# A change to a kernel

A Trainium2 kernel in raw Bass. Each change is traced through the code before it is run; then its result is given, and at the end why.

## The inputs

From the reference program:

~~~python
D_MODEL = 1024
BATCH = 1
SEQ = 256
DEPTH = 1
DEC_BATCH = 8
DEC_SEQ = 1
PAST_LEN = 1024
PAGE_SIZE = 128
SSM_EXPAND = 2
D_INNER = SSM_EXPAND * D_MODEL
SSM_HEAD_DIM = 64
SSM_HEADS = D_INNER // SSM_HEAD_DIM
SSM_GROUPS = 4
SSM_HEADS_PER_GROUP = SSM_HEADS // SSM_GROUPS
D_STATE = 128
CONV_WIDTH = 4
CONV_DIM = D_INNER + 2 * SSM_GROUPS * D_STATE
SSD_CHUNK = 128
ATTN_HEAD_DIM = 64
HEADS_PER_DIL_GROUP = 4
DIL_GROUPS = ((128, 1), (512, 4), (2048, 16))
N_ATTN_HEADS = HEADS_PER_DIL_GROUP * len(DIL_GROUPS)
ATTN_WIDTH = N_ATTN_HEADS * ATTN_HEAD_DIM
ATTN_OUT_WIDTH = HEADS_PER_DIL_GROUP * ATTN_HEAD_DIM
PROJ_SIZES = (D_INNER, CONV_DIM, SSM_HEADS, ATTN_WIDTH, ATTN_WIDTH, ATTN_WIDTH, D_MODEL, D_MODEL)
D_IN_PROJ = D_INNER + CONV_DIM + SSM_HEADS + 3 * ATTN_WIDTH + 2 * D_MODEL
N_EXPERTS = 32
TOP_K = 4
D_FF = D_MODEL
SWIGLU_LIMIT = 7.0
SWIGLU_ALPHA = 1.702
MOE_BLOCK = 128
ALPHA = (2.0 * DEPTH) ** 0.25
BETA = (8.0 * DEPTH) ** -0.25
~~~

The reference program's inputs, by name, type and shape:

~~~text
x_prompt: float32 [1, 256, 1024]
x_sample: float32 [8, 1, 1024]
state_ssm: float32 [1, 8, 32, 64, 128]
state_conv: float32 [1, 8, 3, 3072]
cache_kv_w128: float32 [1, 8, 128, 2, 4, 64]
cache_kv_w512: float32 [1, 8, 512, 2, 4, 64]
cache_kv_w2048: float32 [1, 8, 2048, 2, 4, 64]
w_in: float32 [1, 1024, 9504]
conv_w: float32 [1, 4, 3072]
conv_b: float32 [1, 3072]
dt_bias: float32 [1, 32]
a_log: float32 [1, 32]
d_skip: float32 [1, 32]
ssm_norm_g: float32 [1, 2048]
w_out_ssm: float32 [1, 2048, 1024]
w_out_attn: float32 [1, 256, 1024]
w_out: float32 [1, 1024, 1024]
ln1_g: float32 [1, 1024]
ln1_b: float32 [1, 1024]
w_router: float32 [1, 1024, 32]
b_router: float32 [1, 32]
w_gate_up: float32 [1, 32, 1024, 2048]
b_gate_up: float32 [1, 32, 2048]
w_down: float32 [1, 32, 1024, 1024]
b_down: float32 [1, 32, 1024]
ln2_g: float32 [1, 1024]
ln2_b: float32 [1, 1024]
~~~

## The kernel

This version passes the check below. Parts that the changes do not touch are left out, as marked.

~~~python
from contextlib import ExitStack
import numpy as np
import concourse.bass as bass
from concourse import mybir
F32 = mybir.dt.float32
F32R = mybir.dt.float32r
I32 = mybir.dt.int32
U32 = mybir.dt.uint32
ALU = mybir.AluOpType
ACT = mybir.ActivationFunctionType
X = mybir.AxisListType.X
P = 128
D = 1024
KT = D // P
TP, TS = 256, 8
T = TP + TS
INNER, HEADS, HP, NST, GROUPS = 2048, 32, 64, 128, 4
HPG = HEADS // GROUPS
# ... lines 19 to 39 left out
CH = 2048
RING = 5
# ... lines 42 to 52 left out
def bc(ap, shape):
    return ap.broadcast_to(shape)
def build(nc, x_prompt, x_sample, state_ssm, state_conv, cache_kv_w128, cache_kv_w512, cache_kv_w2048, w_in,
# ... lines 56 to 64 left out
    def S(name):
        if name not in sems:
            sems[name] = keep.enter_context(nc.semaphore(name))
        return sems[name]
    class Chain:
        def __init__(self, eng, name):
            self.eng, self.sem, self.n = eng, S(name), 0
        def then(self, ins):
            self.n = self.n + 1
            ins.then_inc(self.sem, 1)
            self.eng.wait_ge(self.sem, self.n)
    with keep:
# ... lines 77 to 102 left out
        with ExitStack() as raw:
            wraw = sb(raw, "wraw", [P, RING, CH])
        with ExitStack() as raw:
            wlow = sb(raw, "wlow", [P, RING, CH], F32R)
        wnat = sb(keep, "wnat", [P, RING, CH])
# ... lines 108 to 120 left out
        SM, XB = 0, 912
        QK = XB + XT * T
        ZA = QK + QT * T
        SA = ZA + ZT * T
# ... lines 125 to 127 left out
        acum = place(SM, "acum", [HEADS, 2, P])
        hcol = place(SM + 256, "hcol", [HEADS, 8])
        dtok = place(SM + 264, "dtok", [P, 6, HEADS])
        feat = place(SM + 456, "feat", [P, 32])
        head4 = place(SM + 488, "head4", [HEADS, HEADS, 4])
        gn = place(SM + 864, "gn", [P, ZT])
        dec1 = place(SM + 880, "dec1", [P, HEADS])
# ... lines 135 to 144 left out
        wdt = place(QK + 1024, "wdt", [P, KT, HEADS])
        wdt_h = place(QK + 1280, "wdt_h", [P, KT, HEADS], F32R)
        wdt_l = place(QK + 1536, "wdt_l", [P, KT, HEADS], F32R)
# ... lines 148 to 150 left out
        dts = place(SA + 3072, "dts", [HEADS, 8, T])
# ... lines 152 to 154 left out
        acb = place(SA, "acb", [P, 3, HPG, P])
# ... lines 156 to 159 left out
        ctile = place(SA + 5632, "ctile", [P, HPG, P])
# ... lines 161 to 195 left out
        selfo = place(SM, "selfo", [TS, NH * DH])
        mix_hi = place(SA + 2176, "mix_hi", [P, 4, D], F32R)
        gates_hi = place(SA + 6272, "gates_hi", [P, KT // 2, TP], F32R)
        gates_lo = place(SA + (KT // 2) * T, "gates_lo", [P, KT // 2, T], F32R)
        keys_of = (keys01[:, 0], keys01[:, 1], keys2[:, :, :])
        vsel = (vsel0[:, :, :], vsel1[:, :, :], vsel2[:, :, :])
        own_rows = ident[:, :].rearrange("p (q r) -> p q r", r=QW)
        wmx = place(XX, "wmx", [P, 2, CH])
        wmh = place(XX + 2 * CH, "wmh", [P, 4, CH])
        lns = place(XX + 6 * CH, "lns", [QW + TS, 2, 512])
        bdn = place(XX + 6 * CH, "bdn", [P, D])[BLK:BLK + NE, :]
        moe = ExitStack()
        xres = sb(moe, "xres", [P, 3, D])
        lnp = sb(moe, "lnp", [P, 2, D])
        fifth_a = sb(moe, "fifth_a", [P, CH])
        sb(moe, "moe_gap", [P, QK - 6144 - D])
        x1 = sb(moe, "x1", [P, 3, D])
        lg = sb(moe, "lg", [P, 3, NE])
        wr = sb(moe, "wr", [P, KT, NE])
        br = sb(moe, "br", [P, NE])
        lncol = sb(moe, "lncol", [P, KT])
        bw = sb(moe, "bw", [P, NE])
        mx = sb(moe, "mx", [P, 3, 8])
        ix = sb(moe, "ix", [P, 3, 8], U32)
        ixf = sb(moe, "ixf", [P, 3, 8])
        gate = sb(moe, "gate", [P, 3, TOPK])
        gsum = sb(moe, "gsum", [P, 3])
        with ExitStack() as behind:
            hu = sb(behind, "hu", [P, 2, KT * QW])
        with ExitStack() as behind:
            ysamp = sb(behind, "ysamp", [QW + TS, 512])
        pick = sb(moe, "pick", [P, 3, TOPK, NE])
        pick2 = sb(moe, "pick2", [P, 3, TOPK, NE])
        mask = sb(moe, "mask", [P, 3, NE])
        gm = sb(moe, "gm", [P, 3, NE])
        fifth_b = sb(moe, "fifth_b", [P, CH])
        gmT = sb(moe, "gmT", [P, T])[BLK:BLK + NE, :]
        strict = sb(moe, "strict", [P, P])
        ecol = sb(moe, "ecol", [P, NE])
        with ExitStack() as behind:
            gtok = sb(behind, "gtok", [P, TP])
        limits = sb(moe, "limits", [P, TOPK, NE])
        above = sb(moe, "above", [P, TOPK, NE])
        spare64 = sb(moe, "spare64", [P, NE])
        first64 = sb(moe, "first64", [P, NE])
        fold = sb(moe, "fold", [P, NE])
        lpart = sb(moe, "lpart", [P, T])
        cnt = sb(moe, "cnt", [P, 4, NE])
        slot = sb(moe, "slot", [P, 3, NE])
        sl = sb(moe, "sl", [P, 3])
        sl0 = sb(moe, "sl0", [P, 3, 2])
        blkbase = sb(moe, "blkbase", [P, 1])
        ovc = sb(moe, "ovc", [1, MAX_OV, NE])
        tabf = sb(moe, "tabf", [1, MAX_BLK + 5])
        tab = sb(moe, "tab", [1, MAX_BLK + 5], I32)
        lnst = sb(moe, "lnst", [P, 3, 16])
        oneh = sb(moe, "oneh", [P, 3, BLK])
        ohg = sb(moe, "ohg", [P, 3, 2, BLK])
        gcol = sb(moe, "gcol", [P, 3])
        xst = sb(moe, "xst", [P, 2, KT, QW])
        bcur = sb(moe, "bcur", [P, 2 * KT])
        gsam = sb(moe, "gsam", [P, BLK])
        orow = sb(moe, "orow", [P, 512])
        sums = sb(moe, "sums", [TS, 8])
        oneh1 = sb(moe, "oneh1", [P, 3, BLK])
        spare = sb(moe, "spare", [P, 3, CH])
        x1T = [xres[:, t, 0:KT * r].rearrange("p (k i) -> p k i", k=KT) for t, r in ((0, P), (1, P), (2, TS))]
        part_cols = (slice(0, P), slice(P + TS, T), slice(P, P + TS))
        moe.close()
        hturn = place(0, "hturn", [P, 2 * 2 * KT * QW])
        hb = place(D, "hb", [P, 2 * 2 * KT * QW])
        orow_last = place(D, "orow_last", [P, 512])
        gtok_last = place(D + 512, "gtok_last", [P, TP])
        gsam_last = place(D + 512 + TP, "gsam_last", [P, BLK])
        sg = place(2 * D, "sg", [P, 2, KT * QW])
        hst = place(2 * D + 512, "hst", [P, KT, 2, QW])
        xst1 = orow.rearrange("p (h k r) -> p h k r", h=2, r=QW)
        hst_last = xst.rearrange("p h k r -> p (h k r)").rearrange("p (k h r) -> p k h r", h=2, r=QW)
        sb(keep, "arena", [P, ARENA])
# ... lines 275 to 288 stand in the diff
            if u < 4:
                return 2 * INNER + 256 * u
            if u < 12:
                return INNER + 256 * (u - 4)
            if u < 20:
                return 256 * (u - 12)
# ... lines 295 to 301 stand in the diff
            return 30 <= m < 58
        def lows_before(m):
            return sum(by_pool(i) == by_pool(m) for i in range(m + 1))
        MIX_ACT = ("w4", "w5", "g4", "w6", "g6", "w7")
        MIX_DVE = ("g4", "g6", "w4", "w5", "w6", "w7")
        def mix_high_ready(eng, what):
            eng.wait_ge(S("high_done"), NT + MIX_ACT.index(what) + 1)
        def mix_low_ready(eng, what):
            eng.wait_ge(S("low_done"), lows_before(NT - 1) + MIX_DVE.index(what) + 1)
        def mix_part(ring, k):
            return ring[:, native_slot(N_SSM + N_ATT + k // 2), (k % 2) * D:(k % 2 + 1) * D]
        def mix_high(k):
            return mix_hi[:, (3, 2, 0, 1)[k - 4], :]
        def moe_slot(m):
            return (whm[:, 0:2, :], wmh[:, 0:2, :], wmh[:, 2:4, :], wmx[:, :, :], None, wnat[:, 0:2, :], wnat[:, 2:4, :],
                    spare[:, 0:2, :], None)[m % PLACES]
        def in_halves(m):
            return m % PLACES in SPLIT_PLACES
        def moe_half(m, a_):
            if m % PLACES == SPLIT_PLACES[0]:
                return (fifth_a, fifth_b)[a_][:, :]
            if m % PLACES == SPLIT_PLACES[1]:
                return (wnat[:, 4, :], spare[:, 2, :])[a_]
            return moe_slot(m)[:, a_, :]
        def moe_sem(m):
            return S(f"moe_in{m % PLACES}")
        def moe_landed(eng, m, rep=0):
            parts = 2 if in_halves(m) else 1
            eng.wait_ge(moe_sem(m), 16 * parts * (m // PLACES + 1) + 16 * parts * rep)
        def first_chunk(b):
            return PAIR * b - 2
        def gate_up_done(eng, b):
            eng.wait_ge(S("chunk_used"), GU_CH if isinstance(b, int) and b == 0 else PAIR * b + 2)
        block = keep.enter_context(nc.Block())
        @block.sync
        def _(sp):
            def load(n, dst, src):
                sp.dma_start(dst, src).then_inc(S(f"raw_landed{n % RING}"), 16)
            def move_cache(n):
                b, part = divmod(n, 6)
                gi, i, of = (2, part, 4) if part < 4 else (5 - part, 0, 1)
                w = DIL[gi][0]
                row = 2 * HG * DH
                words = (w - 1) * row // of
                src = caches[gi][0, b].rearrange("w t h e -> (w t h e)")[row + i * words:row + (i + 1) * words]
                dst = sample_kv[gi][0, b].rearrange("w t h e -> (w t h e)")[i * words:(i + 1) * words]
                sp.dma_start(dst.rearrange("(p c) -> p c", p=P), src.rearrange("(p c) -> p c", p=P)).then_inc(
                    S("copies_out"), 16)
            sp.dma_start(x_tok[:, 0:2, :], x_prompt[0].rearrange("(t p) d -> p t d", p=P)).then_inc(S("x_in"), 16)
            sp.dma_start(x_tok[0:TS, 2, :], x_sample.rearrange("b s d -> (b s) d")).then_inc(S("x_in"), 16)
            pieces = iter(range(6 * TS))
            def decay_in(it):
# ... lines 354 to 361 stand in the diff
                return t.rearrange("f p b -> p f b")
            def by_head(t):
                return t.rearrange("f (s l) b -> (f s) (l b)", l=16)
            def state_in(b):
                if b >= HSN:
                    sp.wait_ge(S("hs_read"), b - HSN + 1)
                    sp.wait_ge(S(f"hs_out{b % HSN}"), 16 * (b // HSN))
                sp.dma_start(hs[:, b % HSN, :, :].rearrange("p l n -> p (l n)"), state_dram(state_ssm, b)).then_inc(S(f"hs_in{b % HSN}"), 16)
            def state_back(b):
                sp.wait_ge(S("hnew_ready"), b + 1)
                sp.dma_start(state_dram(sample_ssm, b), hs[:, b % HSN, :, :].rearrange("p l n -> p (l n)")).then_inc(S(f"hs_out{b % HSN}"), 16)
            for u in range(N_PROJ):
                if u == 2:
                    sp.dma_start(rows[0:CW, :], conv_w[0]).then_inc(S("rows_in"), 16)
                    sp.dma_start(rows[CW:CW + 1, :], conv_b).then_inc(S("rows_in"), 16)
                    sp.dma_start(rows[5:29, :], state_conv[0].rearrange("b j c -> (b j) c")).then_inc(S("rows_in"), 16)
                    sp.dma_start(wdt[:, :, :], w_in_v[:, :, DT_COL:DT_COL + HEADS]).then_inc(S("wdt_in"), 16)
                    sp.dma_start(gn_rows[:, :], ssm_norm_g[0].rearrange("(a b) -> a b", b=P)).then_inc(S("rows_in"), 16)
# ... lines 380 to 391 stand in the diff
                    decay_in((u - 13) // 2)
                if u == 5:
                    of_quarter = b_gate_up[0].rearrange("e (b q n) -> q e b n", b=4, q=NQ)
                    for q in range(NQ):
                        sp.dma_start(bgu_rows[QW * q:QW * q + NE, :, :], of_quarter[q]).then_inc(S("rows_in"), 16)
                if u == 18:
                    sp.wait_ge(S("ctmp_done"), XT // 2)
                    to_prompt = prompt_conv[0, 0].rearrange("j (f q c) -> q j f c", q=NQ, c=QW)
                    to_samples = sample_conv[0, :, 2, :].rearrange("b (f q c) -> q b f c", q=NQ, c=QW)
                    for q in range(NQ):
                        at = QW * q + QW - TS
                        sp.dma_start(to_prompt[q], tail[at - 3:at, :, :]).then_inc(S("conv_out"), 16)
                        sp.dma_start(to_samples[q], tail[at:at + TS, :, :]).then_inc(S("conv_out"), 16)
                    sp.dma_start(sample_conv[0, :, 0:2, :], state_conv[0, :, 1:3, :]).then_inc(S("conv_out"), 16)
                if u in (10, 14):
                    state_in((u - 10) // 4)
                elif u == 17:
                    with nc.allow_non_contiguous_dma(reason="eight tokens"):
                        sp.wait_ge(S("conv_done"), 12)
                        sp.dma_start(by_feature(x_scratch), xbc[:, X0:X0 + ZT, TP:T]).then_inc(S("xs_out"), 16)
                        sp.wait_ge(S("xs_out"), 16)
                        sp.dma_start(xdts[:, :, :].rearrange("p l b -> p (l b)"), by_head(x_scratch)).then_inc(S("xs_in"), 16)
                elif u >= 19 and u % 2:
                    if u < 19 + 2 * TS:
                        state_back((u - 19) // 2)
                    if u == 17 + 2 * TS:
                        with nc.allow_non_contiguous_dma(reason="eight tokens"):
                            sp.wait_ge(S("hs_read"), TS)
                            sp.dma_start(by_head(y_scratch), ysum[:, :, :].rearrange("p l b -> p (l b)")).then_inc(S("ysc_out"), 16)
                            sp.wait_ge(S("ysc_out"), 16)
                            sp.dma_start(ysf[:, :, :], by_feature(y_scratch)).then_inc(S("ysc_in"), 16)
                elif u >= 20 and u < 20 + 2 * (TS - HSN):
                    state_in((u - 16) // 2)
            def native(i):
                if i < RING:
                    sp.wait_ge(S("tile_done"), 2 * (N_PROJ - RING + i) + 2)
                else:
                    sp.wait_ge(S("native_used"), i - RING + 1)
                dst = wnat[:, native_slot(i), :]
                if i < N_SSM:
                    pair, half = divmod(i, 2)
                    dst = dst.rearrange("p (k c) -> p k c", k=KT)
                    src = w_out_ssm[0, half * D:half * D + D, pair * 256:pair * 256 + 256].rearrange("(k p) c -> p k c", p=P)
                elif i == N_SSM:
                    dst = dst.rearrange("p (a c) -> p a c", a=2)
                    src = w_out_attn[0].rearrange("(a p) c -> p a c", p=P)
                else:
                    r = 256 * (i - N_SSM - N_ATT)
                    dst = dst.rearrange("p (a c) -> p a c", a=2)
                    src = w_out[0, r:r + 256, :].rearrange("(a p) c -> p a c", p=P)
                sp.dma_start(dst, src).then_inc(S(f"native_landed{native_slot(i)}"), 16)
            for i in range(RING):
                native(i)
                for _ in range(3):
                    move_cache(next(pieces))
            sp.wait_ge(S("kvtok_ready"), 2)
            sp.wait_ge(S("qkvs_ready"), 2)
            for gi, (w, _) in enumerate(DIL):
                for kv in range(2):
                    f = 6 * kv + 2 * gi
                    if w == P:
                        sp.dma_start(prompt_kv[gi][0, 0, :, kv].rearrange("t h e -> t (h e)"),
                                     kvtok[:, 1, f:f + 2, :].rearrange("p f c -> p (f c)")).then_inc(S("kv_out"), 16)
                    else:
                        sp.dma_start(prompt_kv[gi][0, 0, w - TP:w, kv].rearrange("(t p) h e -> p t (h e)", p=P),
                                     kvtok[:, :, f:f + 2, :].rearrange("p t f c -> p t (f c)")).then_inc(S("kv_out"), 16)
                    sp.dma_start(sample_kv[gi][0, :, w - 1, kv].rearrange("b h e -> b (h e)"),
                                 qkvs[:, 6 + f:8 + f, :].rearrange("b f c -> b (f c)")).then_inc(S("kv_out"), 16)
            for i in range(RING, N_SSM + N_ATT + N_OUT):
                native(i)
                move_cache(next(pieces))
                if i < N_SSM:
                    move_cache(next(pieces))
            def gate_up(m, e, j):
                rows_ = wgu[bass.ds(e, 1), j * 256:(j + 1) * 256, :]
                if in_halves(m):
                    for a_ in range(2):
                        sp.dma_start(moe_half(m, a_), rows_.rearrange("e (p a) n -> p (e a) n", a=2)[:, a_, :]).then_inc(
                            moe_sem(m), 16)
# ... lines 471 to 521 left out
            with sp.If(more):
                with sp.Fori(NE, nblk) as b:
                    e = sp.value_load(tab[0:1, bass.ds(b, 1)], min_val=0, max_val=NE - 1)
                    before = sp.value_load(tab[0:1, bass.ds(b - 1, 1)], min_val=0, max_val=NE - 1)
                    block_chunks(b, first_chunk(FREE_BLOCK), e, before, PAIR)
# ... lines 527 to 544 left out
        def _(pool):
# ... lines 546 to 563 left out
            def c_tile(gi):
                pool.wait_ge(S("cexp_done"), gi + 1)
                ct = xbc[:, C0 + gi, P:2 * P].unsqueeze(1)
                g.tensor_tensor(ctile[:, :, :], ctile[:, :, :], bc(ct, [P, HPG, P]), ALU.mult).then_inc(
                    S("ctile_ready"), 1)
            def low(m):
                if by_pool(m):
                    pool.wait_ge(S("high_done"), m + 1)
                    g.tensor_tensor(half_of(wlow, m), half_of(wraw, m), high_of(m).bitcast(F32),
                                    ALU.subtract).then_inc(S("low_pool"), 1)
            for it in range(2 * GROUPS):
# ... lines 575 to 580 left out
            for gi in range(GROUPS):
# ... lines 582 to 585 left out
                if gi == 1:
                    pool.wait_ge(S("yz_ready"), GROUPS + 1)
# ... lines 588 to 590 left out
            pool.wait_ge(S("pssm_out"), 16 * GROUPS)
            g.iota(sback[:, :], [[-1, P]], base=P, channel_multiplier=0,
                   allow_small_or_imprecise_dtypes=True).then_inc(S("rel_ready"), 1)
            pool.wait_ge(S("ysq_sum"), GROUPS)
# ... lines 595 to 598 left out
            with nc.allow_non_contiguous_dma(reason="one column per partition"):
                g.dma_start(wr[:, :, :], w_router[0].rearrange("(k p) e -> p k e", p=P)).then_inc(S("router_w"), 16)
                g.dma_start(br[:, :], b_router.broadcast_to([P, NE])).then_inc(S("router_w"), 16)
# ... lines 602 to 608 left out
            for gi, (w, _) in enumerate(DIL):
                if w > TP:
                    dst = prompt_kv[gi][0, 0, 0:w - TP].rearrange("(p a) t h e -> p a (t h e)", p=P)
                    g.dma_start(dst, bc(zero[:, :].unsqueeze(1), [P, (w - TP) // P, 512])).then_inc(
# ... lines 613 to 636 left out
                g.tensor_copy(gcol[:, :], gm[:, :, bass.ds(e, 1)].rearrange("p t e -> p (t e)")).then_inc(
                    S("gcol_ready"), 1)
                g.tensor_copy(bcur[:, :], bgu[:, :, bass.ds(e, 1)].rearrange("p f e -> p (f e)")).then_inc(
                    S("bcur_ready"), 1)
            pool.wait_ge(*reached("slot_ready"))
            row_in_block(0, 0)
            row_in_block(1, 1)
            pool.wait_ge(*reached("gm_ready"))
            columns(0)
            pool.wait_ge(*reached("table_ready"))
            nblk = pool.value_load(tab[0:1, MAX_BLK + 3:MAX_BLK + 4], min_val=NE, max_val=MAX_BLK)
            with pool.Fori(1, nblk) as b:
                e = expert_of(b)
                pool.wait_ge(S("ohg_ready"), b)
                pool.wait_ge(S("bias_added"), b)
                columns(e)
                e2 = expert_of(b + 1)
                pool.wait_ge(S("oneh_ready"), b + 1)
                row_in_block(b + 1, e2)
            pool.wait_ge(S("copies_out"), 16 * 6 * TS)
            pool.wait_ge(S("zeros_out"), 32)
        @block.scalar
        def _(act):
            a = nc.scalar
            own = Chain(act, "act_chain")
            for k in range(KT):
                act.wait_ge(S("xT_psum"), k + 1)
                a.activation(xh[:, k, :], bank[(k + 4) % 8][:, 0:T], ACT.Copy).then_inc(S("xh_done"), 1)
            def high(m):
                raw_ready(act, m // 2)
                if m >= HL:
                    act.wait_ge(S("tile_done"), m - HL + 1)
                a.activation(high_of(m), half_of(wraw, m), ACT.Copy).then_inc(S("high_done"), 1)
            raw_ready(act, 0)
            a.activation(high_of(0)[:, 0:4, :], half_of(wraw, 0)[:, 0:4, :], ACT.Copy).then_inc(S("high_done"), 1)
            for m in range(1, HL):
                high(m)
                if m == 1:
                    act.wait_ge(S("wdt_in"), 16)
                    a.activation(wdt_h[:, :, :], wdt[:, :, :], ACT.Copy).then_inc(stage("wdt_high"), 1)
            act.wait_ge(*reached("params_psum"))
            for i in range(2):
                a.activation(cs[:, 12 * i:12 * i + 12, 0:29], bank[i][:, 0:12 * 32].rearrange(
                    "p (f c) -> p f c", c=32)[:, :, 0:29], ACT.Copy).then_inc(S("params_ready"), 1)
            a.activation(gn[:, :], bank[3][:, 0:ZT], ACT.Copy).then_inc(S("params_ready"), 1)
            def slot(m):
                act.wait_ge(S("tile_done"), m + 1)
                out = bank[6 + m % 2][:, 0:T]
                if m < XT:
                    u, k = divmod(m, 2)
                    act.wait_ge(S("params_ready"), 3)
                    if u >= 3:
                        act.wait_ge(S("conv_done"), u - 2)
                    w = cs[:, conv_tile(m), :]
                    a.activation(xbc[:, m, :], out, ACT.Copy)
                    a.activation(ctmp[:, u % 3, k, :], out, ACT.Identity, bias=w[:, 4:5], scale=w[:, 3:4]).then_inc(
                        S("bank_free"), 1)
                elif m < Q_AT:
                    a.activation(zz[:, m - Z_AT, :], out, ACT.Silu).then_inc(S("bank_free"), 1)
                elif m < G_AT:
                    a.activation(qkv[:, m - Q_AT, :], out, ACT.Copy).then_inc(S("bank_free"), 1)
                else:
                    a.activation(gates[:, m - G_AT, :], out, ACT.Sigmoid).then_inc(S("bank_free"), 1)
                if m + HL < NT:
                    high(m + HL)
            def conv_silu(u):
                act.wait_ge(S("ctmp_done"), u + 1)
                a.activation(xbc[:, 2 * u:2 * u + 2, :], ctmp[:, u % 3, :, :], ACT.Silu).then_inc(S("conv_done"), 1)
            for u in range(XT // 2):
                slot(2 * u)
                slot(2 * u + 1)
                if u == 0:
                    act.wait_ge(*reached("dt_abs"))
                    own.then(a.activation(dts[:, 1, :], dts[:, 1, :], ACT.Exp))
                    a.activation(dts[:, 1, :], dts[:, 1, :], ACT.Ln, bias=1.0).then_inc(S("dt_ln"), 1)
                    act.wait_ge(S("cols_in"), 48)
                    a.activation(hcol[:, 2:3], hcol[:, 1:2], ACT.Exp).then_inc(S("dt_ln"), 1)
                if u == 1:
                    act.wait_ge(*reached("acum_ready"))
# ... lines 716 to 722 stand in the diff
                                 ACT.Copy).then_inc(S("dtok_ready"), 1)
                    a.activation(feat[:, :], bank[1][:, 0:32], ACT.Copy).then_inc(S("dtok_ready"), 1)
                    a.activation(dec1[:, :], bank[2][:, 0:HEADS], ACT.Copy).then_inc(S("dtok_ready"), 1)
                if u >= 2:
                    conv_silu(u - 2)
            slot(XT)
            conv_silu(10)
            slot(XT + 1)
            conv_silu(11)
            def ssd_prepare(it):
                gi, c = divmod(it, 2)
                act.wait_ge(S("ssd_prep"), it + 1)
                if it >= 2:
                    act.wait_ge(S("ssd_state"), it - 1)
                a.activation(btok[:, it % 2, :], bank[1][:, 0:P], ACT.Copy).then_inc(S("btok_ready"), 1)
                act.wait_ge(S(f"acb_in{it % 3}"), 16 * (it // 3 + 1))
                lm = acb[:, it % 3, :, :]
                if c == 1:
                    if gi:
                        act.wait_ge(S("ssd_y"), it - 1)
                    a.activation(ctile[:, :, :], lm, ACT.Exp).then_inc(S("cexp_done"), 1)
                    act.wait_ge(S("cexp_done"), gi + 1)
                for h in range(HPG):
                    hh = gi * HPG + h
                    last = a.activation(lm[:, h, :], lm[:, h, :], ACT.Relu, bias=dtok[:, 2 + c, hh:hh + 1], scale=-1.0)
                own.then(last)
                a.activation(lm, lm, ACT.Exp, scale=-1.0).then_inc(S("lexp_done"), 1)
            def first_state(gi):
                act.wait_ge(S("ssd_state"), 2 * gi + 1)
                if gi:
                    act.wait_ge(S("ssd_y"), 2 * gi)
                    act.wait_ge(S("hT_ready"), gi)
                a.activation(s0[:, :], bank[5], ACT.Copy).then_inc(S("s0_ready"), 1)
            def state_out(gi):
                act.wait_ge(S("hturn_psum"), gi + 1)
                a.activation(hT[:, :], bank[5], ACT.Copy).then_inc(S("hout_ready"), 1)
                act.wait_ge(S("hout_ready"), gi + 1)
                act.dma_start(prompt_ssm[0, 0, gi * HPG:(gi + 1) * HPG].rearrange("(i q) p n -> (q p) i n", q=2),
                              hT[:, :].rearrange("p (i n) -> p i n", n=P)).then_inc(S("pssm_out"), 16)
            slot(26)
            act.wait_ge(*reached("bcrow_psum"))
            a.activation(bcrow[:, :], bank[3][:, 0:2 * P], ACT.Copy).then_inc(S("bcrow_ready"), 1)
            ssd_prepare(0)
            for it in range(2 * GROUPS):
                m = 26 + 4 * it
                if it == 3:
                    act.wait_ge(S("conv_out"), 16 * 9)
                    act.wait_ge(S("conv_done"), 12)
                if it:
                    slot(m)
                if it % 2 == 1:
                    first_state(it // 2)
                slot(m + 1)
                if it >= 2 and it % 2 == 0:
                    state_out(it // 2 - 1)
                if it + 1 < 2 * GROUPS:
                    ssd_prepare(it + 1)
                slot(m + 2)
                slot(m + 3)
            act.wait_ge(S("ssd_y"), 2 * GROUPS)
            act.wait_ge(S("ssd_state"), 2 * GROUPS)
            slot(58)
            slot(59)
            def squares(gi):
                act.wait_ge(S("yz_ready"), (3, 3, 4, 5)[gi])
                if gi >= 2:
                    act.wait_ge(S("ss_psum"), gi - 1)
                a.activation(ysq[:, gi % 2, :, :], zz[:, 4 * gi:4 * gi + 4, :], ACT.Square).then_inc(S("ysq_ready"), 1)
            slot(60)
            slot(61)
            state_out(GROUPS - 1)
            slot(62)
            squares(0)
            slot(63)
            squares(1)
            slot(64)
            slot(65)
            squares(2)
# ... lines 801 to 823 left out
            act.wait_ge(S("yz_ready"), GROUPS + 1)
# ... lines 825 to 834 left out
            act.wait_ge(S("pssm_out"), 16 * GROUPS)
# ... lines 836 to 889 left out
            act.dma_start(lnp[:, 0, :], ln1_g.broadcast_to([P, D])).then_inc(S("xres_in"), 16)
            act.dma_start(lnp[:, 1, :], ln1_b.broadcast_to([P, D])).then_inc(S("xres_in"), 16)
# ... lines 892 to 901 left out
            def gates_split(k):
                act.wait_ge(S("merge_done"), k // 2 + 1)
                act.wait_ge(S("branch_b"), KT // 2)
                a.activation(gates_hi[:, k - 4:k - 2, :], gates[:, k:k + 2, 0:TP], ACT.Copy).then_inc(S("high_done"), 1)
# ... lines 906 to 931 left out
            act.dma_start(lnp[:, 0, :], ln2_g.broadcast_to([P, D])).then_inc(S("ln2_in"), 16)
            act.dma_start(lnp[:, 1, :], ln2_b.broadcast_to([P, D])).then_inc(S("ln2_in"), 16)
            for i, row in enumerate((ln2_g, ln2_b)):
                for half, (at, n) in enumerate(((0, QW), (QW, TS))):
                    act.dma_start(lns[at:at + n, i, :], row[:, 512 * half:512 * half + 512].broadcast_to([n, 512])).then_inc(
# ... lines 937 to 951 left out
            def gate_rows(b, at=2, tok=gtok, sam=gsam):
                act.wait_ge(S("gt_done"), b + 1)
                a.activation(tok[:, :], bank[at][:, 0:TP], ACT.Copy)
                a.activation(sam[0:BLK, 0:TS], bank[at][0:BLK, TP:T], ACT.Copy)
                a.activation(sam[BLK:P, QW:QW + TS], bank[at][BLK:P, TP:T], ACT.Copy).then_inc(S("gt_ready"), 1)
# ... lines 957 to 987 left out
        def _(dve):
# ... lines 989 to 994 left out
            def low(m):
# ... lines 996 to 998 left out
                v.tensor_tensor(half_of(wlow, m), half_of(wraw, m), high_of(m).bitcast(F32), ALU.subtract).then_inc(
                    S("low_done"), 1)
            raw_ready(dve, 0)
            own.then(v.tensor_copy(high_of(0)[:, 4:8, :], half_of(wraw, 0)[:, 4:8, :]))
            dve.wait_ge(S("high_done"), 1)
            for ks in (slice(0, 4), slice(4, 8)):
                v.tensor_tensor(half_of(wlow, 0)[:, ks, :], half_of(wraw, 0)[:, ks, :],
# ... lines 1006 to 1016 left out
            own.then(v.tensor_scalar(dts[:, 0, :], bank[4][0:HEADS, 0:T], hcol[:, 0:1], None, ALU.add))
# ... lines 1018 to 1022 left out
            own.then(v.tensor_tensor(stprod[:, :, :, :], cs[:, :, 5:29].rearrange("p f (b j) -> p f b j", j=CW - 1),
                                     bc(cs[:, :, 0:CW - 1].unsqueeze(2), [P, XT, TS, CW - 1]), ALU.mult))
# ... lines 1025 to 1029 left out
            for c in range(2):
                own.then(v.tensor_tensor_scan(acum[:, c, :], ones[0:HEADS, :], dts[:, 3, c * P:(c + 1) * P], 0.0,
                                              ALU.mult, ALU.add))
            for c in range(2):
                last = v.tensor_scalar(dts[:, 4, c * P:(c + 1) * P], acum[:, c, :], acum[:, c, P - 1:P], None,
                                       ALU.subtract)
            last.then_inc(stage("acum_ready"), 1)
            v.tensor_copy(dts[:, 7, 0:8], dts[:, 2, TP:T]).then_inc(S("dt_ready"), 1)
            v.tensor_scalar(dts[:, 6, HEADS:2 * HEADS], ident[0:HEADS, 0:HEADS], hcol[:, 3:4], None, ALU.mult).then_inc(
                S("dt_ready"), 1)
            v.tensor_copy(head4[:, :, :], bc(ident[0:HEADS, 0:HEADS].unsqueeze(2), [HEADS, HEADS, 4])).then_inc(
                S("dt_ready"), 1)
            dve.wait_ge(S("dt_exp"), 3)
            v.tensor_tensor(dts[:, 5, 0:TP], dts[:, 4, 0:TP], dts[:, 2, 0:TP], ALU.mult).then_inc(S("dt_ready"), 1)
            v.tensor_scalar(dts[:, 6, 0:HEADS], ident[0:HEADS, 0:HEADS], hcol[:, 4:5], None, ALU.mult).then_inc(
                S("dt_ready"), 1)
            steps = Chain(dve, "conv_steps")
            def convolve(u):
# ... lines 1048 to 1050 left out
                for m in range(1, CW):
                    for k in range(2):
                        t = ctmp[:, u % 3, k, :]
                        last = v.scalar_tensor_tensor(out=t[:, m:TP], in0=xbc[:, 2 * u + k, 0:TP - m],
                                                      scalar=cs[:, f + k, 3 - m:4 - m], in1=t[:, m:TP], op0=ALU.mult,
# ... lines 1056 to 1058 left out
                t = ctmp[:, u % 3, :, TP:T]
# ... lines 1060 to 1073 left out
            xs_ = xbc[:, X0:X0 + ZT, TP:T]
            v.tensor_tensor(xskip[:, :, :], xs_, bc(feat[:, 16:32].unsqueeze(2), [P, ZT, TS]), ALU.mult)
            def per_head(ap, n):
                return bc(ap.unsqueeze(2), [P, HPG, n])
            def ssd_prepare(it):
                gi, c = divmod(it, 2)
                heads = slice(gi * HPG, (gi + 1) * HPG)
# ... lines 1081 to 1090 left out
            def ssd_scores(it):
                dve.wait_ge(S("cbm_ready"), it + 1)
                dve.wait_ge(S("lexp_done"), it + 1)
                lm = acb[:, it % 3, :, :]
                v.tensor_tensor(lm, lm, bc(cbm[:, it % 2, :].unsqueeze(1), [P, HPG, P]), ALU.mult).then_inc(
# ... lines 1096 to 1108 left out
            def decayed_state(gi):
# ... lines 1110 to 1113 left out
                own.then(v.tensor_tensor(h, s0[:, :].rearrange("p (h e) -> p h e", e=HP),
                                         per_head(dec1[:, gi * HPG:(gi + 1) * HPG], HP), ALU.mult))
            def all_rows(b, at):
                return bc(bank[2 + b % 2][:, at:at + P].unsqueeze(1), [P, ZT, P])
            def new_state(b):
                dve.wait_ge(S("bc_psum"), b + 1)
                if b == 0:
                    dve.wait_ge(S("xs_in"), 16)
                    own.then(v.tensor_tensor(xdts[:, :, :], xdts[:, :, :], bc(feat[:, 0:TS].unsqueeze(1), [P, ZT, TS]),
# ... lines 1123 to 1136 left out
            for it in range(2 * GROUPS):
# ... lines 1138 to 1144 left out
                if it + 1 < 2 * GROUPS:
# ... lines 1146 to 1155 left out
                if it and it + 1 < 2 * GROUPS:
                    ssd_scores(it + 1)
            low(62)
            ssd_finish(2 * GROUPS - 1)
            low(63)
            dve.wait_ge(S("y_done"), 2 * GROUPS)
            dve.wait_ge(S("bank_free"), Q_AT)
            for i in range(ZT // 2):
                if i == 4:
# ... lines 1165 to 1167 left out
                    v.tensor_tensor(zz[:, :, TP:T], zz[:, :, TP:T], xs_, ALU.mult).then_inc(S("yz_ready"), 1)
                if i in (2, 5):
                    low(64 + i // 5)
                z = zz[:, 2 * i:2 * i + 2, 0:TP]
                last = v.tensor_tensor(z, z, xbc[:, X0 + 2 * i:X0 + 2 * i + 2, 0:TP], ALU.mult)
# ... lines 1173 to 1194 left out
            dve.wait_ge(S("ss_psum"), GROUPS)
# ... lines 1196 to 1203 left out
            for gi in range(GROUPS):
# ... lines 1205 to 1302 left out
            v.tensor_tensor(ss[:, :, :], ss[:, :, :], bc(sst[:, 0, :].unsqueeze(2), [TS, NH, P + 1]),
# ... lines 1304 to 1311 left out
            own.then(v.tensor_tensor(ss[:, :, :], ss[:, :, :], bc(sst[:, 7, :].unsqueeze(2), [TS, NH, P + 1]), ALU.mult))
# ... lines 1313 to 1323 left out
            v.tensor_tensor(sown[:, :, :].rearrange("p r (h e) -> p r h e", e=DH),
                            bank[5].rearrange("p (r h e) -> p r h e", r=2, e=DH),
                            bc(own_head[:, :].unsqueeze(1).unsqueeze(3), [P, 2, HG, DH]), ALU.mult).then_inc(
                S("sown_ready"), 1)
            dve.wait_ge(*reached("so_psum"))
            v.tensor_copy(oT[:, :, TP:T], bank[4][:, 0:2 * TS].rearrange("p (f b) -> p f b", b=TS)).then_inc(
# ... lines 1330 to 1350 left out
            def gates_low(k):
                mix_high_ready(dve, f"g{k}")
                v.tensor_tensor(gates_lo[:, k - 4:k - 2, 0:TP], gates[:, k:k + 2, 0:TP],
# ... lines 1354 to 1411 left out
            def chosen(lo, hi):
                n = hi - lo
                own.then(v.tensor_tensor(pick[:, lo:hi, :, :], bc(ecol[:, :].unsqueeze(1).unsqueeze(1), [P, n, TOPK, NE]),
                                         bc(ixf[:, lo:hi, 0:TOPK].unsqueeze(3), [P, n, TOPK, NE]), ALU.is_equal))
# ... lines 1416 to 1424 left out
            def first_one_hot(n, at, lo, hi):
                return v.tensor_tensor(at[:, lo:hi, :], bc(iota64[:, :].unsqueeze(1), [P, hi - lo, BLK]),
# ... lines 1427 to 1456 left out
            def each_tile(ap):
                return bc(ap.unsqueeze(1), [P, 3, NE])
# ... lines 1459 to 1464 left out
            own.then(v.tensor_tensor(above[:, :, :], bc(total.unsqueeze(1), [P, TOPK, NE]), limits[:, :, :], ALU.is_gt))
# ... lines 1466 to 1480 left out
            own.then(v.tensor_tensor(gate[:, :, :], gate[:, :, :], bc(gsum[:, :].unsqueeze(2), [P, 3, TOPK]), ALU.mult))
            own.then(v.tensor_tensor(pick2[:, :, :, :].rearrange("p t j e -> p (t j) e"),
                                     pick[:, :, :, :].rearrange("p t j e -> p (t j) e"),
                                     bc(gate[:, :, :].rearrange("p t j -> p (t j)").unsqueeze(2), [P, 3 * TOPK, NE]),
# ... lines 1485 to 1489 left out
            own.then(v.tensor_tensor(ovc[:, :, :], ovc[:, :, :], bc(incl[0:1, :].unsqueeze(1), [1, MAX_OV, NE]),
# ... lines 1491 to 1501 left out
            def one_hot(n):
                dve.wait_ge(S("sl_ready"), n + 1)
                dve.wait_ge(S("ohg_ready"), n)
                v.tensor_tensor(oneh[:, :, :], bc(iota64[:, :].unsqueeze(1), [P, 3, BLK]),
                                bc(sl[:, :].unsqueeze(2), [P, 3, BLK]), ALU.is_equal).then_inc(S("oneh_ready"), 1)
            def gated(b, at=oneh):
                dve.wait_ge(S("oneh_ready"), b + 1)
                dve.wait_ge(S("gcol_ready"), b + 1)
                v.tensor_tensor(ohg[:, :, :, :], bc(at[:, :, :].unsqueeze(2), [P, 3, 2, BLK]),
                                bc(gcol[:, :].unsqueeze(2).unsqueeze(3), [P, 3, 2, BLK]), ALU.mult).then_inc(
                    S("ohg_ready"), 1)
            def hidden(b, at=0):
# ... lines 1514 to 1518 left out
                v.tensor_tensor(hb[:, :].rearrange("p (h f r) -> p h f r", h=2, r=QW),
                                hturn[:, :].rearrange("p (h f r) -> p h f r", h=2, r=QW),
                                bc(bcur[:, :].unsqueeze(1).unsqueeze(3), [P, 2, 2 * KT, QW]), ALU.add).then_inc(
# ... lines 1522 to 1595 left out
        def _(pe):
# ... lines 1597 to 1612 left out
            def project(m):
# ... lines 1614 to 1627 left out
                last.then_inc(S("tile_done"), 1)
# ... lines 1629 to 1638 left out
            for k in range(KT):
                out = bank[4][0:HEADS, 0:T]
# ... lines 1641 to 1649 left out
            for a_, k in enumerate((2, 3, 5)):
                for c in range(2):
                    src = acum[:, c, :] if k == 3 else dts[:, k, c * P:(c + 1) * P]
                    o = (2 * a_ + c) * HEADS
                    tr(bank[0][:, o:o + HEADS], src, ident[0:HEADS, 0:HEADS])
            mm(bank[1][:, 0:16], head4[:, :, :].rearrange("h a q -> h (a q)"), dts[:, 7, 0:16], start=True, stop=True)
            for q in range(2):
                mm(bank[1][q * HP:(q + 1) * HP, 16:32], ones[0:HEADS, 0:HP],
                   dts[:, 6, HEADS:2 * HEADS].rearrange("h (f q) -> h q f", q=2)[:, q, :], start=True, stop=True)
            mm(bank[2][:, 0:HEADS], ones[0:HEADS, :], dts[:, 6, 0:HEADS], start=True, stop=True).then_inc(stage("dt_psum"), 1)
# ... lines 1660 to 1676 left out
            def ssd_finish(it):
# ... lines 1678 to 1687 left out
                for h in range(HPG):
                    q, f = h % 2, h // 2
                    out = bank[4][q * HP:(q + 1) * HP, f * P:(f + 1) * P]
                    last = mm(out, xdt[:, it % 2, h * HP:(h + 1) * HP], acb[:, it % 3, h, :], start=True, stop=(c == 0))
# ... lines 1692 to 1700 left out
            def bc_rows():
                for gi in range(GROUPS):
# ... lines 1703 to 1706 left out
            def bc_spread(b):
# ... lines 1708 to 1711 left out
                for gi in range(GROUPS):
# ... lines 1713 to 1727 left out
            for it in range(1, 2 * GROUPS):
# ... lines 1729 to 1731 left out
                if it + 1 < 2 * GROUPS:
# ... lines 1733 to 1739 left out
            turn_state(GROUPS - 1)
# ... lines 1741 to 1747 left out
            pe.wait_ge(S("y_done"), 2 * GROUPS)
# ... lines 1749 to 1757 left out
            pe.wait_ge(S("hout_ready"), GROUPS)
# ... lines 1759 to 1766 left out
            for gi in range(GROUPS):
# ... lines 1768 to 1772 left out
            def sample_turns():
                pe.wait_ge(*reached("norm_done"))
                for f in range(QT):
                    if f < 16:
                        last = tr(bank[f // 4][0:TS, (f % 4) * P:(f % 4 + 1) * P], qkv[:, f, TP:T], ident[:, :])
                    else:
                        last = mm(bank[0][QW:QW + TS, (f - 16) * P:(f - 15) * P], qkv[:, f, TP:T], ident[:, :],
# ... lines 1780 to 1938 left out
            for k in range(KT):
                for q in range(NQ):
                    last = mm(bank[4][QW * q:QW * q + TS, 0:256], gates[:, k, TP:T], w[k // 2][:, k % 2, 256 * q:256 * q + 256],
# ... lines 1942 to 1960 left out
            def rank_of(at, m, s, first, final):
                return mm(bank[6][:, at * NE:(at + 1) * NE], m[:, :], mask[:, s, :], start=first, stop=final)
            def of_quarter(t, q):
                return x1[:, t, :].rearrange("p (j q i a) -> p q j a i", q=NQ, i=QW, a=2)[:, q, :, :, :]
            def first_rows(ts, first, final):
                if first:
# ... lines 1967 to 1969 left out
                pe.wait_ge(S("x1_done"), 4 if first else 6)
                for h in range(2):
                    for t in ts:
                        for q in range(NQ):
                            last = mm(bank[4 + h][q * QW:(q + 1) * QW, 0:256], oneh[:, t, h * QW:(h + 1) * QW],
                                      of_quarter(t, q), start=(first and t == ts[0]), stop=(final and t == ts[-1]))
# ... lines 1976 to 2025 left out
            def experts_bias():
# ... lines 2027 to 2031 left out
                for half in range(2):
                    mm(bank[7][QW * half:QW * half + TS, :], gmT[:, TP:T], bdn[:, 512 * half:512 * half + 512],
# ... lines 2034 to 2090 left out
            def combine(b, final, first=False):
# ... lines 2092 to 2095 left out
                for t in range(2):
                    for half in range(2):
                        rows_ = slice(BLK * half, BLK * half + BLK)
                        last = mm(bank[3 + 2 * t + half], tok[rows_, t * P:(t + 1) * P], out[rows_, :], start=first,
# ... lines 2100 to 2102 left out
                last = mm(bank[7][0:BLK, :], sam[:, :], out[:, :], start=first, stop=final)
# ... lines 2104 to 2162 left out
_OUTS = ([(1, TP, D), (TS, 1, D), (1, 1, HEADS, HP, NST), (1, 1, CW - 1, CONV_DIM)]
         + [(1, 1, w, 2, HG, DH) for w in _KV]
         + [(1, TS, HEADS, HP, NST), (1, TS, CW - 1, CONV_DIM)]
         + [(1, TS, w, 2, HG, DH) for w in _KV])
def kernel(**inputs):
# ... lines 2168 to 2171 left out
    for name in _INS:
        a = np.ascontiguousarray(inputs[name])
        arrays[f"in_{name}_dram"] = a
        args.append(nc.dram_tensor(f"in_{name}_dram", a.shape, mybir.dt.from_np(a.dtype), kind="ExternalInput").ap())
    for i, shape in enumerate(_OUTS):
        args.append(nc.dram_tensor(f"out_{i}_dram", shape, F32, kind="ExternalOutput").ap())
# ... lines 2178 to 2180 left out
~~~

## The check

Each version is built for the chip and then run in the instruction-level simulator with its race detector on. The run must end, and the outputs must be finite and agree with the reference within bounds. A version can fail by a data race, a semaphore race, a deadlock, NaN or inf, wrong values, a read of memory that it has not written, or a refusal by the build. The simulator fills memory that was never written with NaN and refuses most reads of bytes that still belong to an earlier tile.

## Change 1, to the kernel above

~~~diff
--- before.py
+++ after.py
@@ -275,14 +275,25 @@
         w_in_v = w_in[0].rearrange("(k p) n -> p k n", p=P)
         wgu = w_gate_up[0]
         wdn = w_down[0]
-        def raw_ready(eng, n):
+        def load_of(u):
+            return u - u % RING % 2 if 2 <= u < 32 and u % RING < 4 else u
+        def units_of(u):
+            return 2 if load_of(u + 1) == u else 1
+        def raw_ready(eng, u):
+            n = load_of(u)
             eng.wait_ge(S(f"raw_landed{n % RING}"), 16 * (n // RING + 1))
+        def raw_place(ring, u):
+            first, n = load_of(u), units_of(load_of(u))
+            at = ring[:, first % RING:first % RING + n, :].rearrange("p a w -> p (a w)")
+            return at.rearrange("p (k n) -> p k n", k=KT)
         def native_slot(i):
             return (i + 2) % RING
         def native_ready(eng, i):
             eng.wait_ge(S(f"native_landed{native_slot(i)}"), 16 * (i // RING + 1))
         def half_of(ring, m):
-            return ring[:, (m // 2) % RING, :].rearrange("p (k n) -> p k n", k=KT)[:, :, (m % 2) * P:(m % 2) * P + P]
+            u = m // 2
+            at = (u - load_of(u)) * 256 + (m % 2) * P
+            return raw_place(ring, u)[:, :, at:at + P]
         def high_of(m):
             return wh[:, m % HL, :].rearrange("p (k n) -> p k n", k=KT)
         def w_in_col(u):
@@ -295,7 +306,7 @@
             return DT_COL + HEADS + 256 * (u - 20)
         def conv_tile(f):
             return 16 + f if f < X0 else f - X0
-        a_scratch = nc.dram_tensor("a_scratch", (HEADS, TP), F32, kind="Internal").ap()
+        a_scratch = nc.dram_tensor("a_scratch", (GROUPS, 2, HPG, P), F32, kind="Internal").ap()
         x_scratch = nc.dram_tensor("x_scratch", (ZT, P, TS), F32, kind="Internal").ap()
         y_scratch = nc.dram_tensor("y_scratch", (ZT, P, TS), F32, kind="Internal").ap()
         def by_pool(m):
@@ -354,8 +365,8 @@
                 gi, c = divmod(it, 2)
                 if it >= 3:
                     sp.wait_ge(S("ssd_y"), it - 2)
-                src = a_scratch[gi * HPG:(gi + 1) * HPG, c * P:(c + 1) * P].unsqueeze(0).broadcast_to([P, HPG, P])
-                sp.dma_start(acb[:, it % 3, :, :], src).then_inc(S(f"acb_in{it % 3}"), 16)
+                src = a_scratch[gi, c].rearrange("h l -> (h l)").unsqueeze(0).broadcast_to([P, HPG * P])
+                sp.dma_start(acb[:, it % 3, :, :].rearrange("p h l -> p (h l)"), src).then_inc(S(f"acb_in{it % 3}"), 16)
             def state_dram(t, b):
                 return t[0, b].rearrange("h (q p) n -> (h q) (p n)", q=4)
             def by_feature(t):
@@ -380,12 +391,14 @@
                     sp.wait_ge(S("x_in"), 32)
                     sp.wait_ge(S("rows_in"), 64)
                 if u >= RING:
-                    sp.wait_ge(S("tile_done"), 2 * (u - RING) + 2)
+                    before = u + units_of(u) - 1 - RING
+                    sp.wait_ge(S("tile_done"), 2 * (load_of(before) + units_of(load_of(before)) - 1) + 2)
                     if 5 < u < 17 or u > 33 or (u >= 18 and u % 2 == 0):
                         move_cache(next(pieces))
-                load(u, wraw[:, u % RING, :].rearrange("p (k n) -> p k n", k=KT), w_in_v[:, :, w_in_col(u):w_in_col(u) + 256])
+                if load_of(u) == u:
+                    load(u, raw_place(wraw, u), w_in_v[:, :, w_in_col(u):w_in_col(u) + 256 * units_of(u)])
                 if u == 9:
-                    sp.wait_ge(S("a_out"), 16)
+                    sp.wait_ge(S("a_out"), 16 * GROUPS)
                 if u in (9, 11, 13):
                     decay_in((u - 9) // 2)
                 elif u >= 19 and u % 2 and u < 13 + 4 * GROUPS:
@@ -716,7 +729,9 @@
                     a.activation(dts[:, 4, 0:TP], dts[:, 4, 0:TP], ACT.Exp, scale=-1.0).then_inc(S("dt_exp"), 1)
                     a.activation(hcol[:, 4:5], acum[:, 1, P - 1:P], ACT.Exp).then_inc(S("dt_exp"), 1)
                     a.activation(dts[:, 7, 8:16], dts[:, 3, TP:T], ACT.Exp).then_inc(S("dt_exp"), 1)
-                    act.dma_start(a_scratch, acum[:, :, :].rearrange("h c l -> h (c l)")).then_inc(S("a_out"), 16)
+                    for gi in range(GROUPS):
+                        act.dma_start(a_scratch[gi].rearrange("c h l -> h c l"), acum[gi * HPG:(gi + 1) * HPG, :, :]).then_inc(
+                            S("a_out"), 16)
                 if u == 3:
                     act.wait_ge(*reached("dt_psum"))
                     a.activation(dtok[:, :, :], bank[0][:, 0:6 * HEADS].rearrange("p (a h) -> p a h", a=6),
~~~

### Trace

**Step 1. Hunks in order.**
- Hunk 1 adds `load_of`, `units_of` and `raw_place`, and rewrites `raw_ready` and `half_of`. It touches the ring that `wraw` and `wlow` share, and the semaphores `raw_landed0..4`.
- Hunk 2 reshapes `a_scratch` from (32, 256) to (4, 2, 8, 128).
- Hunk 3 makes `decay_in` read one run of 1024 words, broadcast into `acb[:, it % 3]`.
- Hunk 4, in the SP loop, has a new `tile_done` threshold, a load issued only where `load_of(u) == u`, and an `a_out` wait of 64.
- Hunk 5 has ACT issue four DMAs to `a_scratch`, each incrementing `a_out` by 16.

**Step 2. Which units pair.** `load_of(u)` is `u - u % RING % 2` when `2 <= u < 32` and `u % RING < 4`, with RING = 5.
- 0 and 1 are single (below 2).
- 2 and 3 give 2. Unit 4 is single.
- 5 and 6 give 5, 7 and 8 give 7, and 9 is single.
- The pattern repeats: (10,11), (12,13), 14, up to (25,26), (27,28), 29, (30,31).
- 32 and above are single again.

The unit count follows from the constants. XT is 3072/128 = 24 tiles, z has 16, q/k/v 18 and the gates 16, so there are 74 tiles and 37 units. That agrees with `native`, where unit `N_PROJ - RING` = 32 sits in slot 2, equal to `native_slot(0)`.

**Step 3. Are the columns of a pair adjacent in DRAM?** `w_in_col` changes formula at u = 4, 12 and 20. A bad pair would be (3,4), (11,12) or (19,20). None exists: 3 ends a pair, 11 ends one, and 19 is single in slot 4. So `w_in_col(u):w_in_col(u) + 256 * units_of(u)` covers the right 512 columns.

**Step 4. Does the layout agree between writer and readers?** For u = 5, `raw_place` takes `ring[:, 0:2, :]`, flattens it to 4096 words and views it as [P, 8, 512]. The source is [P, 8, 512], so the shapes match.
- For m = 13, u = 6 and `load_of` is 5, so `at` = 1*256 + 128 = 384 and the columns are 384 to 511. That is right.
- `wlow` occupies the same bytes as `wraw`, because each is allocated in a stack that closes before the next.
- Both go through `half_of`, so each subtraction writes exactly where it reads and leaves the partner unit's columns alone.

**Step 5. Is a slot reused before its tiles are finished?** The wait uses `before = u + units_of(u) - 1 - RING`.
- u = 5: before = 1, single, so the wait is 4 and units 0 and 1 are done.
- u = 7: before = 3 in pair 2, wait 8.
- u = 10: before = 6 in pair 5, wait 14.
- u = 30: before = 26 in pair 25, wait 54.
- u = 32: before = 27, whose pair runs to 28, wait 58. Slot 2 still holds words of both units, so both must be done, and they are.
- u = 35: before = 30 in pair 30, wait 64.

Every overwrite is ordered behind the last tile of the previous holder, so no data race appears here.

**Step 6. Do the later thresholds close a cycle with ACT?** ACT runs `high(m + HL)` after `slot(m)`, and PE can go about two tiles further on banks 6 and 7. For pair 10, `high(20)` comes after `slot(20 - HL)`, with 23 - HL tiles reachable against 14 needed, so HL up to 9 is safe. The value of HL is in lines left out. This one stays open, and step 9 does not rest on it.

**Step 7. The a_scratch path.**
- ACT writes `a_scratch[gi].rearrange("c h l -> h c l")`, shape [8, 2, 128], from `acum[gi * HPG:(gi + 1) * HPG, :, :]`, also [8, 2, 128].
- The source starts at partition 0, 8, 16 or 24, and it is a DMA that takes its partitions from dim 0.
- `act.wait_ge(*reached("acum_ready"))` precedes it.
- SP then reads `a_scratch[gi, c]` as (h l), which is acum of head 8gi + h, chunk c, position l. These are the same values as before.

Four DMAs share `a_out`, and the Trainium skill's page on DMA warns that an intermediate count does not tell which bytes have landed. Here SP waits for `16 * GROUPS` = 64, the full sum, so all four have landed. Whether a left-out line also waits on `a_out` is not shown.

**Step 8. Do the raw_landed counts still match?** The increment is `sp.dma_start(dst, src).then_inc(S(f"raw_landed{n % RING}"), 16)`, called only when `load_of(u) == u`. The wait is `16 * (n // RING + 1)` with `n = load_of(u)`. That formula assumes one load per ring turn in each slot. Slot by slot:
- Slot 0: loads 0, 5, 10, ..., 35. Unit 35 waits 16*8 = 128 and there are eight loads. It agrees.
- Slot 2: loads 2, 7, ..., 27, 32. Unit 32 waits 16*7 = 112 and there are seven loads. It agrees.
- Slot 4: loads 4, 9, ..., 34. Unit 34 waits 112 and there are seven loads. It agrees.
- Slot 3: units 3, 8, 13, 18, 23 and 28 are second halves, each signalled on slot 2's semaphore. The only load under slot 3 is unit 33, so `raw_landed3` reaches 16 at most.
- Slot 1: unit 1 loads alone, units 6 to 31 are second halves, and unit 36 loads alone. `raw_landed1` reaches 32 at most.

**Step 9. Does anything wait on slots 3 and 1 at the end of the loop?** `load_of(33)` is 33, because 33 is not below 32. So `raw_ready(act, 33)` waits `raw_landed3` ≥ 16*(33 // 5 + 1) = 112. `high(66)` makes that call, reached from `slot(66 - HL)` through `if m + HL < NT: high(m + HL)`. The semaphore stops at 16, so the wait is never met.

Unit 36 repeats it: the wait is 16*8 = 128 on `raw_landed1`, which stops at 32. No printed line adds to either semaphore besides `load`.

With ACT stuck at `high(66)`, `high_done` stays short of 67, `low(66)` and tile 66 cannot run, and `native` waits on `tile_done` for ever.

**Step 10. Could something else fail earlier?** Units 0 to 32 have matching counts: unit 1 waits 16 with one load, and units 3, 8, ..., 28 wait on slot 2's semaphore at the count of their first half. Steps 3 to 5 and 7 give no race and no wrong value on the way. The new views all keep a contiguous last dim, and the broadcast source is legal for a DMA, so no refusal by the build shows.

**Step 11. Weighing.** The certain fault is the unreachable count on `raw_landed3`, and then on `raw_landed1`, once pairing ends at unit 32. It holds on every schedule. The possible HL cycle of step 6 would be the same kind of failure. The forecast is a hang: ACT waits for 112 on a semaphore that gets 16.

Verdict before the run: it deadlocks (chance of passing: 3 in 100).

### Result

The version deadlocked.

~~~text
DeadlockException: Deadlock detected!
simulate(): machine quiescent with 28 timeline(s) still parked — deadlock:
  core 0 I-1529: parked on SemWait { wait: SyncWait { sync_type: semaphore, id: 125, ant_name: Some("raw_landed3"), wait_mode: sem_ge_imm, wait_value: Some(112), wait_reg: None }, receive_overhead_ns: 4 }
  core 0 I-213: parked on SemWait { wait: SyncWait { sync_type: semaphore, id: 107, ant_name: Some("tile_done"), wait_mode: sem_ge_imm, wait_value: Some(66), wait_reg: None }, receive_overhead_ns: 0 }
  core 0 I-2338: parked on SemWait { wait: SyncWait { sync_type: semaphore, id: 161, ant_name: Some("high_done"), wait_mode: sem_ge_imm, wait_value: Some(67), wait_reg: None }, receive_overhead_ns: 7 }
  core 0 I-5123: parked on SemWait { wait: SyncWait { sync_type: semaphore, id: 188, ant_name: Some("bank_free"), wait_mode: sem_ge_imm, wait_value: Some(64), wait_reg: None }, receive_overhead_ns: 12 }
[cut]
~~~

## Trying a fix

Step 9 names it: raw_landed3 is parked at 112, the count raw_ready(act, 33) asks for, while only load 33 raises it, to 16. raw_landed1 would follow at unit 36. raw_ready must count the loads actually issued in the slot, so the pairing can stay.

~~~diff
--- before.py
+++ after.py
@@ -282,5 +282,6 @@
         def raw_ready(eng, u):
             n = load_of(u)
-            eng.wait_ge(S(f"raw_landed{n % RING}"), 16 * (n // RING + 1))
+            loads = sum(load_of(i) == i for i in range(n % RING, n + 1, RING))
+            eng.wait_ge(S(f"raw_landed{n % RING}"), 16 * loads)
         def raw_place(ring, u):
             first, n = load_of(u), units_of(load_of(u))
~~~

The threshold becomes 16 for unit 33 and 32 for unit 36, exactly what the loads supply; slots 0, 2 and 4 keep their counts. The tile_done wait of 66 belongs to native(0), so SP had issued every load and the possible HL cycle did not close. Each load follows the last tile of its slot's previous holder, so no count mixes two flights. The remaining risk is a left-out line that waits on a_out for 16. Chance of passing: 88 in 100.

The patched version passed the check.

The run confirms the per-slot count of real loads: the patched version passes, though it was not run on a chip. The patch cures the fault, adds no order beyond what the loads require and keeps all the pairing. No left-out wait on `a_out` failed the check, which was the forecast's one guess about unprinted lines. `raw_ready` is the only printed wait on the `raw_landed` semaphores; `native_ready` has a formula of the same shape, but on the `native_landed` semaphores, which these changes leave alone. The `a_scratch` hunks were not tested alone.

## Why change 1 failed

A wait must not exceed the sum of its increments. The rule follows from the code: `16 * (n // RING + 1)` counts one load per ring turn in each slot. Before the change each unit was loaded separately, so the formula was exact. A chip would hang as well, since no printed line other than `load` adds to that semaphore.

The trace in hindsight. The forecast of a hang was right and by the true cause; steps 8 and 9 decided it, and the thresholds of step 5 hold. Step 9's chain is incomplete: `native` waits for 66, which tiles 0 to 65 would meet, so the missing tile 66 alone does not hold it; the parked `bank_free` wait likely does. Step 6 rested on the unprinted HL and step 7 on unseen `a_out` waits; the patched version keeps both and passes, so neither stops the simulator. Unit 36's fault is gone in the patched version.

To carry over. When loads on a ring are merged so that some slots no longer get their own load, recount each slot's semaphore increments against every wait formula, above all where merging stops and a slot is loaded again.
